# A change to a kernel

A Trainium2 kernel in raw Bass. Each change is traced through the code before it is run; then its result is given, and at the end why.

## The inputs

From the reference program:

~~~python
D_MODEL = 1024
BATCH = 1
SEQ = 512
DEPTH = 2
N_MIXERS = 2
ALPHA = (2 * DEPTH) ** 0.25
BETA = (8 * DEPTH) ** -0.25
LN_EPS = 1e-5
N_A = (DEPTH + 1) // 2
N_B = DEPTH // 2
D_FF = 2816
ML_HEADS = 4
ML_DQK = D_MODEL // (2 * ML_HEADS)
ML_DV = D_MODEL // ML_HEADS
ML_QK = ML_HEADS * ML_DQK
ML_PROJ = 2 * ML_QK + 2 * D_MODEL + 4 * ML_HEADS
CHUNK = 64
HEAD_DIM = 64
N_Q_HEADS = D_MODEL // HEAD_DIM
N_KV_HEADS = 4
GROUP = N_Q_HEADS // N_KV_HEADS
WINDOW = 128
BLOCK = 128
AT_PROJ = (N_Q_HEADS + 2 * N_KV_HEADS) * HEAD_DIM
MASK_VALUE = -1e30
HG_HEADS = 4
HG_DIM = 128
HG_WIDTH = HG_HEADS * HG_DIM
HG_CHUNK = 64
NSA_HEADS = 8
NSA_KV_HEADS = 2
NSA_GROUP = NSA_HEADS // NSA_KV_HEADS
NSA_DIM = 64
NSA_WIDTH = NSA_HEADS * NSA_DIM
NSA_KV_WIDTH = NSA_KV_HEADS * NSA_DIM
CMP_LEN = 32
CMP_STRIDE = 16
CMP_HIDDEN = 256
SLC_LEN = 64
SLC_TOP = 16
SLC_QBLOCK = 32
WINDOW_2 = 512
SWA_QBLOCK = 128
N_BRANCH = 3
MIX_WIDTH = HG_WIDTH + NSA_WIDTH
ROPE_THETA = 10000.0
def setup_inputs(seed=0):
    out = dict(first_inputs(seed))
    for name, value in second_inputs(seed + 1).items():
        if name != "x":
            out[name + "_2"] = value
    return out
def setup_inputs(seed=0):
    import zlib
    import numpy as np
    out = dict(_drawn_inputs(seed))
    spreads = {}
    factors = {'ml_norm_g': 8.0,
     'at_sink': 8.0,
     'hg_lb_logits_2': 8.0,
     'q_gain_2': 7.082,
     'k_gain_2': 7.718,
     'cmp_pe_k_2': 7.852}
    for name, (base, spread) in spreads.items():
        noise = np.random.default_rng([zlib.crc32(name.encode()), seed]).standard_normal(out[name].shape)
        drawn = base * np.exp(spread * noise) if base else spread * noise
        out[name] = __import__('jax').numpy.asarray(drawn.astype(out[name].dtype))
    for name, factor in factors.items():
        out[name] = (out[name] * factor).astype(out[name].dtype)
    return out
~~~

## The kernel

This version passes the check below. Parts that the changes do not touch are left out, as marked.

~~~python
from contextlib import ExitStack
import numpy as np
import concourse.bass as bass
from concourse import mybir
P = 128
T = 512
D = 1024
KD = D // P
FF = 2816
KF = FF // P
ALPHA = 4 ** 0.25
LN_EPS = 1e-5
RMS_EPS = 1e-6
NEG = -1e30
UT = 8
NRAW = 5
NW = 4
NLD = 4
AHEAD = 2
ALU = mybir.AluOpType
ACT = mybir.ActivationFunctionType
AX = mybir.AxisListType.X
F32 = mybir.dt.float32
F32R = mybir.dt.float32r
U32 = mybir.dt.uint32
V_LNG, V_LNB = 0, 48
V_EPS = 96
V_GB = 100
V_MNG = 104
V_SINK = 112
V_LB = 128
V_HGN = 144
V_QG, V_KG = 146, 148
V_NM, V_NF = 156, 172
V_N = 192
def lay_tables():
    p = np.arange(P)[:, None]
    f = np.arange(P)[None, :]
    one = np.ones((P, P), np.float32)
    causal = np.where(f >= p, 0.0, NEG)
    acausal = np.where(f <= p, 0.0, NEG)
    t = {"ident": (p == f), "mean1024": one / 1024}
    for h in (16, 8, 4, 2, 1):
        t[f"lv{h}"] = (p // (2 * h) == f // (2 * h)) & (p % (2 * h) < h) & (f % (2 * h) >= h)
    t["mean128"] = one / 128
    t["keep"] = np.broadcast_to((np.arange(T) % P != 0)[None, :], (P, T))
    t["le"] = acausal
    rot = np.zeros((P, P))
    for i in range(P):
        if i % 64 < 32:
            rot[i + 32, i] = -1.0
        else:
            rot[i - 32, i] = 1.0
    t["rot"] = rot
    t["mean64"] = (p // 64 == f // 64) / 64.0
    ends = np.arange(31) * 16 + 31
    tok = np.arange(4)[None, :, None] * P + p[:, :, None]
    seen = np.zeros((P, 4, 32), bool)
    seen[:, :, :31] = ends[None, None, :] <= tok
    t["cneg"] = np.where(seen, 0.0, NEG).reshape(P, P)
    t["cone"] = seen.reshape(P, P).astype(np.float32)
    half = 32
    freqs = np.float32(10000.0) ** (-np.arange(half, dtype=np.float32) / np.float32(half))
    ang = np.arange(T, dtype=np.float32)[None, :] * freqs[np.arange(P) % half][:, None]
    t["cos"] = np.cos(ang.astype(np.float32))
    t["sin"] = np.sin(ang.astype(np.float32))
    t["mle"] = acausal
    t["mge"] = causal
    t["one"] = one
    t["mean256"] = one / 256
    kj = np.arange(3 * P)[None, :]
    rel = p - kj + P
    t["dist"] = np.where(np.abs(rel) <= P, np.abs(rel), 1e30)
    return {k: np.ascontiguousarray(v, np.float32) for k, v in t.items()}
def table_spans():
    at, spans = 0, {}
    for k, v in lay_tables().items():
        spans[k] = (at, v.shape[1])
        at += v.shape[1]
    return spans, at
SPANS, TABLE_N = table_spans()
MARKS = []
class Queue:
    def __init__(self, sem):
        self.sem = sem
        self.n = 0
        self.items = []
        self.seen = {}
    def wait(self, waits):
        for w in waits:
            if w is None:
                continue
            if isinstance(w, (list, tuple)) and not (len(w) == 2 and isinstance(w[0], str)):
                self.wait(w)
                continue
            sem, value = w
            if self.seen.get(sem, 0) < value:
                self.seen[sem] = value
                self.items.append(("wait", sem, value))
    def put(self, fn, waits, signal=True):
        self.wait(waits)
        if not signal:
            self.items.append(("do", fn, None))
            return None
        self.n += 1
        self.items.append(("do", fn, self.sem))
        return (self.sem, self.n)
    def play(self, eng, sems):
        for kind, a, b in self.items:
            if kind == "wait":
                eng.wait_ge(sems[a], b)
            else:
                ins = a(eng)
                if b is not None:
                    ins.then_inc(sems[b], 1)
class Vec(Queue):
    def tt(self, out, a, b, op, *w):
        return self.put(lambda e: e.tensor_tensor(out, a, b, op), w)
    def ts(self, out, a, s1, op0, *w, s2=None, op1=None):
        if op1 is None:
            return self.put(lambda e: e.tensor_scalar(out, a, s1, None, op0), w)
        return self.put(lambda e: e.tensor_scalar(out, a, s1, s2, op0, op1), w)
    def stt(self, out, a, s, b, op0, op1, *w):
        return self.put(lambda e: e.scalar_tensor_tensor(out=out, in0=a, scalar=s, in1=b, op0=op0, op1=op1), w)
    def copy(self, out, a, *w):
        return self.put(lambda e: e.tensor_copy(out, a), w)
    def recip(self, out, a, *w):
        return self.put(lambda e: e.reciprocal(out, a), w)
    def scan(self, out, a, b, op0, op1, *w):
        return self.put(lambda e: e.tensor_tensor_scan(out, a, b, 0.0, op0, op1), w)
    def maxneg(self, out, a, *w):
        return self.put(lambda e: e.tensor_reduce(out, a, AX, ALU.max, negate=True), w)
    def pick(self, out, mask, a, *w):
        return self.put(lambda e: e.copy_predicated(out, mask, a), w)
    def fill(self, out, v, *w):
        return self.put(lambda e: e.memset(out, v), w)
class Act(Queue):
    def act(self, out, a, func, *w, scale=1.0, bias=0.0, total=None):
        if total is None:
            return self.put(lambda e: e.activation(out, a, func, bias=bias, scale=scale), w)
        return self.put(lambda e: e.activation(out, a, func, bias=bias, scale=scale, accum_out=total), w)
    def copy(self, out, a, *w):
        return self.put(lambda e: e.activation(out, a, ACT.Copy), w)
class Pe(Queue):
    def mm(self, out, l, r, start, stop, *w, signal=False):
        return self.put(lambda e: e.matmul(out, l, r, start=start, stop=stop), w, signal)
    def turn(self, out, a, ident, *w, signal=False):
        return self.put(lambda e: e.transpose(out, a, ident), w, signal)
class Buf:
    def __init__(self, ap):
        self.ap = ap
        self.free = []
def f32(ap):
    return ap.bitcast(F32)
def interleave(main, side, ratio):
    owed = 0.0
    for _ in main:
        owed += ratio
        while owed >= 1.0:
            owed -= 1.0
            if next(side, "end") == "end":
                owed = -1e9
    for _ in side:
        pass
def run_all(g):
    for _ in g:
        pass
def build(nc, xin, wst, vec, tab, mats_in, out, plan):
    with ExitStack() as ctx:
        def sem(name):
            return ctx.enter_context(nc.semaphore(name))
        def sb(name, shape, dt=F32, scope=ctx):
            return scope.enter_context(nc.sbuf_tensor(name, shape, dt))
        sems = {k: sem("s_" + k) for k in ("pe", "dve", "act", "pool", "out")}
        for i in range(NLD):
            sems[f"ld{i}"] = sem(f"s_ld{i}")
        for i in range(NRAW):
            sems[f"raw{i}"] = sem(f"s_raw{i}")
        pe, dve, act, pool = Pe("pe"), Vec("dve"), Act("act"), Vec("pool")
        sp = Queue("sp")
        ps = ctx.enter_context(nc.psum_tensor("ps", [P, 8, 512], F32))
        bank = [Buf(ps[:, i, :]) for i in range(8)]
        raw = [sb(f"raw{i}", [P, UT * P]) for i in range(NRAW)]
        whi = [sb(f"whi{i}", [P, UT * P], F32R) for i in range(NW)]
        wlo = [sb(f"wlo{i}", [P, UT * P], F32R) for i in range(NW)]
        xr = sb("xr", [P, KD, T])
        xh = sb("xh", [P, KD, T], F32R)
        xl = sb("xl", [P, KD, T], F32R)
        vc = sb("vc", [P, V_N])
        res = sb("res", [P, 2 * P])
        tmp = [Buf(sb(f"tmp{i}", [P, T])[:, :]) for i in range(5)]
        ident, mean1024 = res[:, 0:P], res[:, P:2 * P]
        def table(tile, first, last=None):
            a = SPANS[first][0]
            z = sum(SPANS[last or first])
            return load(tile, tab[:, a:z])
        loads = [0]
        def load(dst, src, *w):
            i, n = loads[0] % NLD, loads[0] // NLD
            loads[0] += 1
            sp.wait([w, (f"ld{i}", 16 * n) if n else None])
            sp.items.append(("dma", lambda e: e.dma_start(dst, src), f"ld{i}"))
            return (f"ld{i}", 16 * (n + 1))
        n_units = wst.shape[0]
        unit = [0]
        prepared = [0]
        ready = {}
        spent = {}
        rawfree = {}
        def prep(u):
            if u >= n_units:
                return
            r, s = u % NRAW, u % NW
            sp.wait([rawfree.get(u - NRAW)])
            sp.items.append(("dma", lambda e: e.dma_start(raw[r][:, :], wst[u, :, :]), f"raw{r}"))
            landed = (f"raw{r}", 16 * (u // NRAW + 1))
            prepared[0] = u + 1
            return landed
        landed = {}
        fetched = [0]
        def fetch(u):
            while fetched[0] <= u and fetched[0] < n_units:
                landed[fetched[0]] = prep(fetched[0])
                fetched[0] += 1
        split_n = [0]
        def split(u):
            while split_n[0] <= u and split_n[0] < n_units:
                v = split_n[0]
                fetch(v + NRAW - 1)
                r, s = v % NRAW, v % NW
                a = act.copy(whi[s][:, :], raw[r][:, :], landed[v], spent.get(v - NW))
                d = dve.tt(wlo[s][:, :], raw[r][:, :], f32(whi[s][:, :]), ALU.subtract, landed[v], a, spent.get(v - NW))
                ready[v] = [a, d]
                rawfree[v] = d
                split_n[0] += 1
        tile_n = [0]
        def gemm(kt, hi, lo, out, waits, *w, first=True, last=True, n=None):
            tok = None
            for k in range(kt):
                u, j = divmod(tile_n[0], UT)
                need = []
                if j == 0 or k == 0:
                    split(u + AHEAD)
                    need = ready[u]
                s = u % NW
                wh, wl = whi[s][:, j * P:(j + 1) * P], wlo[s][:, j * P:(j + 1) * P]
                a = first and k == 0
                b = last and k == kt - 1
                pe.mm(out, wh, hi(k), a, False, need, waits(k), *(w if k == 0 else ()))
                pe.mm(out, wh, lo(k), False, False)
                tok = pe.mm(out, wl, hi(k), False, b, signal=(j == UT - 1 or k == kt - 1))
                if j == UT - 1:
                    spent[u] = tok
                tile_n[0] += 1
                if k % UT in st["ticks"]:
                    tick()
            return tok
        def pair(b0, b1):
            u = tile_n[0] // UT
            split(u + 1 + AHEAD)
            toks = [None, None]
            for k in range(KD):
                for i, b in enumerate((b0, b1)):
                    s = (u + i) % NW
                    wh, wl = whi[s][:, k * P:(k + 1) * P], wlo[s][:, k * P:(k + 1) * P]
                    pe.mm(b.ap, wh, xh[:, k, :], k == 0, False, ready[u + i], st["x"][k], b.free)
                    pe.mm(b.ap, wh, xl[:, k, :], False, False)
                    toks[i] = pe.mm(b.ap, wl, xh[:, k, :], False, k == KD - 1, signal=(k == KD - 1))
                if k in st["ticks"]:
                    tick()
            spent[u], spent[u + 1] = toks
            tile_n[0] += 2 * UT
            st["xused"] = toks[1]
            tick()
            return toks
        pending = []
        def spawn(g, now=False):
            if now:
                next(g, None)
            pending.append(g)
        def tick():
            for g in list(pending):
                if next(g, "end") == "end":
                    pending.remove(g)
        def drain():
            while pending:
                tick()
        def take(free):
            while not free:
                yield
            return free.pop(0)
        st = {"xr": [None] * KD, "x": [[] for _ in range(KD)], "xused": None, "ticks": (3,)}
        rot = [0]
        def next_bank(k=4):
            b = bank[rot[0] % k]
            rot[0] += 1
            return b
        def xk(k):
            return st["x"][k]
        def project(b):
            t = gemm(KD, lambda k: xh[:, k, :], lambda k: xl[:, k, :], b.ap, xk, b.free)
            st["xused"] = t
            tick()
            return t
        xs = xin.rearrange("(k p) t -> p k t", p=P)
        fetch(0)
        xt = [load(xr[:, 0:4, :], xs[:, 0:4, :]), load(xr[:, 4:8, :], xs[:, 4:8, :])]
        fetch(1)
        c0 = [load(vc[:, :], vec), table(res[:, :], "ident", "mean1024")]
        for k in range(KD):
            a = act.copy(xh[:, k, :], xr[:, k, :], xt[k // 4])
            d = dve.tt(xl[:, k, :], xr[:, k, :], f32(xh[:, k, :]), ALU.subtract, a)
            st["x"][k] = [a, d]
            st["xr"][k] = d
            if k == 1:
                split(1)
        dve.wait([c0])
        act.wait([c0])
        pe.wait([c0])
        def prescale():
            for k in range(KD):
                st["xr"][k] = pool.ts(xr[:, k, :], xr[:, k, :], ALPHA, ALU.mult, st["xr"][k], s2=1.0, op1=ALU.mult)
        class Norm:
            def __init__(self, square):
                self.square = square
                self.acc = tmp[4]
                self.tok = None
            def add(self, k, t):
                z = xr[:, k, :]
                if self.square:
                    if k == 0:
                        self.tok = act.act(self.acc.ap, z, ACT.Square, t, self.acc.free)
                    else:
                        s = tmp[k % 2]
                        a = act.act(s.ap, z, ACT.Square, t, s.free)
                        self.tok = pool.tt(self.acc.ap, self.acc.ap, s.ap, ALU.add, a, self.tok)
                        s.free = [self.tok]
                elif k == 0:
                    self.tok = pool.put(lambda e: e.tensor_copy(self.acc.ap, z), [t, self.acc.free])
                else:
                    self.tok = pool.tt(self.acc.ap, self.acc.ap, z, ALU.add, t, self.tok)
        def layer_norm(nm, l, scale_next):
            b = next_bank()
            m = pe.mm(b.ap, mean1024, nm.acc.ap, True, True, nm.tok, b.free, signal=True)
            nm.acc.free = [m]
            b2 = next_bank()
            t = None
            dt = []
            for k in range(KD):
                d = dve.tt(xr[:, k, :], xr[:, k, :], b.ap, ALU.subtract, m, st["xr"][k])
                dt.append(d)
                s = tmp[k % 2]
                a = act.act(s.ap, xr[:, k, :], ACT.Square, d, s.free)
                t = pe.mm(b2.ap, mean1024, s.ap, k == 0, k == KD - 1, a, b2.free if k == 0 else None, signal=True)
                s.free = [t]
            b.free = [dt[-1]]
            sd, rc = tmp[2], tmp[3]
            a = act.act(sd.ap, b2.ap, ACT.Sqrt, t, sd.free, bias=vc[:, V_EPS:V_EPS + 1])
            b2.free = [a]
            r = dve.recip(rc.ap, sd.ap, a, rc.free)
            sd.free = [r]
            for k in range(KD):
                g, o = vc[:, V_LNG + 8 * l + k:V_LNG + 8 * l + k + 1], vc[:, V_LNB + 8 * l + k:V_LNB + 8 * l + k + 1]
                n = dve.tt(xr[:, k, :], xr[:, k, :], rc.ap, ALU.mult, r)
                a = act.act(xh[:, k, :], xr[:, k, :], ACT.Identity, n, st["xused"], scale=g, bias=o)
                y = dve.ts(xr[:, k, :], xr[:, k, :], g, ALU.mult, a, n, s2=o, op1=ALU.add)
                d = dve.tt(xl[:, k, :], xr[:, k, :], f32(xh[:, k, :]), ALU.subtract, y, st["xused"])
                st["x"][k] = [a, d]
                st["xr"][k] = d
            rc.free = [d]
            if scale_next:
                prescale()
        def rms_norm(nm, col):
            b = next_bank()
            m = pe.mm(b.ap, mean1024, nm.acc.ap, True, True, nm.tok, b.free, signal=True)
            nm.acc.free = [m]
            sd, rc = tmp[2], tmp[3]
            a = act.act(sd.ap, b.ap, ACT.Sqrt, m, sd.free, bias=vc[:, V_EPS + 1:V_EPS + 2])
            b.free = [a]
            r = dve.recip(rc.ap, sd.ap, a, rc.free)
            sd.free = [r]
            for k in range(KD):
                g = vc[:, col + k:col + k + 1]
                s = tmp[k % 2]
                n = dve.tt(s.ap, xr[:, k, :], rc.ap, ALU.mult, r, st["xr"][k], s.free)
                a = act.act(xh[:, k, :], s.ap, ACT.Copy, n, st["xused"], scale=g)
                d = dve.stt(xl[:, k, :], s.ap, g, f32(xh[:, k, :]), ALU.mult, ALU.subtract, a, n, st["xused"])
                s.free = [d]
                st["x"][k] = [a, d]
            rc.free = [d]
        def residual(k, b, t, by, nm):
            d = dve.stt(xr[:, k, :], b.ap, by, xr[:, k, :], ALU.mult, ALU.add, t, st["xr"][k])
            b.free = [d]
            st["xr"][k] = d
            if nm is not None:
                nm.add(k, d)
        mem_free = []
        def ffn(by, nm):
            scope = ExitStack()
            hh = sb(f"hh{unit[0]}", [P, KF, T], F32R, scope)
            hl = sb(f"hl{unit[0]}", [P, KF, T], F32R, scope)
            unit[0] += 1
            free = list(mem_free)
            hready = []
            for j in range(KF):
                bg, bu = next_bank(), next_bank()
                tg, tu = pair(bg, bu)
                s, h = tmp[j % 2], tmp[2 + j % 2]
                a = act.act(s.ap, bg.ap, ACT.Silu, tg, s.free)
                d = dve.tt(h.ap, s.ap, bu.ap, ALU.mult, a, tu, h.free)
                bg.free, bu.free, s.free = [a], [d], [d]
                a = act.copy(hh[:, j, :], h.ap, d, free)
                d = dve.tt(hl[:, j, :], h.ap, f32(hh[:, j, :]), ALU.subtract, a, free)
                h.free = [d]
                hready.append([a, d])
            for f in range(KD):
                b = next_bank()
                t = gemm(KF, lambda k: hh[:, k, :], lambda k: hl[:, k, :], b.ap, lambda k: hready[k], b.free)
                residual(f, b, t, by, nm)
            mem_free[:] = [t]
            scope.close()
        def out_proj(nm):
            bs = [next_bank(), next_bank()]
            for f, t in enumerate(pair(*bs)):
                residual(f, bs[f], t, 1.0, nm)
            for f in range(2, KD):
                b = next_bank()
                t = project(b)
                residual(f, b, t, 1.0, nm)
        def to_tokens(dst, src, b, *w):
            for i in range(4):
                t = pe.turn(b.ap[:, i * P:(i + 1) * P], src[:, i * P:(i + 1) * P], ident, *(list(w) + b.free if i == 0 else []), signal=(i == 3))
            c = dve.copy(dst, b.ap.rearrange("p (i f) -> p i f", i=4), t)
            b.free = [c]
            return t, c
        def mark(name):
            MARKS.append((name, sum(x[0] == "do" for x in pe.items)))
        def fence(last=None):
            if last is None:
                last = [(q.sem, q.n) for q in (pe, act, dve, pool) if q.n]
            for q in (pe, act, dve, pool, sp):
                q.wait(list(last))
        def col(c, n=1, rows=slice(0, P)):
            return vc[rows, c:c + n]
        def over(ap, n):
            return ap[:, None, :].broadcast_to([ap.shape[0], n, ap.shape[1]])
        def along(ap, n):
            return ap[:, :, None].broadcast_to([ap.shape[0], ap.shape[1], n])
        def zeros(places):
            for x in places:
                t = pool.fill(x, 0.0, (pool.sem, pool.n))
            return t
        def store_parts(k, src, *w):
            a = act.copy(xh[:, k, :], src, *w)
            d = dve.tt(xl[:, k, :], src, f32(xh[:, k, :]), ALU.subtract, a, *w)
            st["x"][k] = [a, d]
            return d
        def mlstm():
            fence(mem_free)
            scope = ExitStack()
            def bufs(name, n, shape):
                return [Buf(sb(f"m{name}{i}", shape, F32, scope)) for i in range(n)]
            qb, kb, vb = bufs("q", 2, [P, T]), bufs("k", 2, [P, T]), bufs("v", 2, [P, 4, 2 * P])
            og = sb("mo", [P, 8, T], F32, scope)
            hs = sb("mh", [P, 8, T], F32, scope)
            tb = sb("mtb", [P, 4 * P], F32, scope)
            le, ge, one, mean256 = (tb[:, i * P:(i + 1) * P] for i in range(4))
            ct = table(tb[:, :], "mle", "mean256")
            rows = [sb(f"mr{i}", [64, T], F32, scope) for i in range(3)]
            nM, nm, fx = (r[:, :] for r in rows)
            at = sb("mat", [P, 4 * 64], F32, scope)
            nb, nkb, eb = bufs("n", 2, [P, T]), bufs("nk", 2, [P, T]), bufs("e", 2, [P, T])
            wt, pt = bufs("w", 2, [P, T]), bufs("p", 2, [P, T])
            banks, temps = bank[2:8], tmp[0:5]
            done = {}
            st["ticks"] = (2, 5)
            def gates(b, t):
                four = []
                for _ in range(4):
                    four.append((yield from take(temps)))
                g, f, e1, e2 = (x.ap for x in four)
                a = act.act(g, b.ap, ACT.Identity, t, [x.free for x in four], bias=col(V_GB))
                b.free = [a]
                d = dve.copy(f[0:64, :], g[64:128, :], a)
                yield
                a = act.act(e1[0:64, :], f[0:64, :], ACT.Abs, d)
                a = act.act(e2[0:64, :], e1[0:64, :], ACT.Exp, a, scale=-1.0)
                d = dve.ts(e2[0:64, :], e2[0:64, :], 1.0, ALU.add, a)
                a = act.act(e1[0:64, :], e2[0:64, :], ACT.Ln, d)
                d = dve.stt(f[0:64, :], f[0:64, :], 0.0, e1[0:64, :], ALU.min, ALU.subtract, a)
                d1 = dve.fill(e2[0:64, :], 1.0)
                yield
                dve.scan(e1[0:32, :], e2[0:32, :], f[0:32, :], ALU.mult, ALU.add, d, d1)
                d = dve.scan(e1[32:64, ::-1], e2[32:64, :], f[32:64, ::-1], ALU.mult, ALU.add)
                d = dve.tt(fx, g[0:64, :], e1[0:64, :], ALU.subtract, d)
                dve.scan(f[0:32, :], fx[0:32, :], fx[0:32, :], ALU.max, ALU.max, d)
                d = dve.scan(f[32:64, ::-1], fx[32:64, ::-1], fx[32:64, ::-1], ALU.max, ALU.max)
                d = dve.ts(nM, f[0:64, :], -1.0, ALU.mult, d, s2=1.0, op1=ALU.mult)
                r = dve.tt(nm, nM, e1[0:64, :], ALU.subtract, d)
                for x in four:
                    x.free = [r]
# ... lines 502 to 505 left out
                for i in range(4):
                    t = pe.turn(b.ap[:, i * 64:(i + 1) * 64], fx[:, i * P:(i + 1) * P], ident[0:64, 0:64], r, b.free, signal=True)
                done["at"] = act.copy(at[:, :], b.ap[:, 0:256], t)
                b.free = [done["at"]]
                banks.append(b)
                done["rows"] = r
                spawn(bound(0, 0))
            def bound(h, r):
                n = 2 * h + r
                one_row = ident[0:64, 32 * r + h:32 * r + h + 1].broadcast_to([64, P])
                m, nk, e = nb[n % 2], nkb[n % 2], eb[n % 2]
                b = yield from take(banks)
# ... lines 518 to 523 left out
                banks.append(b)
                blocks = lambda x: x.rearrange("p (i f) -> p i f", i=4)
                d = dve.tt(blocks(nk.ap[:, :]), blocks(m.ap[:, :]), over(ge if r == 0 else le, 4), ALU.add, a, nk.free, ct)
                done["b", n] = (a, a2, d)
            def mix(h):
                need = [("q", h), ("k", h), ("v", h, 0), ("v", h, 1), "at"]
                while any(x not in done for x in need):
                    yield
                q, k, v = qb[h % 2], kb[h % 2], vb[h % 2]
                for r in range(2):
                    n = 2 * h + r
                    while ("b", n) not in done:
                        yield
                    if n < 7:
                        spawn(bound((n + 1) // 2, (n + 1) % 2))
                    a, a2, d = done["b", n]
                    m, e, nk = nb[n % 2], eb[n % 2], nkb[n % 2]
                    acc = None
                    for i, s in enumerate(range(4) if r == 0 else range(3, -1, -1)):
                        lo, hi = (s * P, T) if r == 0 else (0, (s + 1) * P)
                        b = yield from take(banks)
                        w, p = wt[i % 2], pt[i % 2]
                        t = pe.mm(b.ap[:, lo:hi], k.ap[:, s * P:(s + 1) * P], q.ap[:, lo:hi], True, True, b.free, done["q", h], done["k", h], signal=True)
                        bias = at[:, s * 64 + 32 * r + h:s * 64 + 32 * r + h + 1]
                        x = act.act(w.ap[:, s * P:(s + 1) * P], nk.ap[:, s * P:(s + 1) * P], ACT.Exp, d, done["at"], w.free, bias=bias)
                        olo, ohi = ((s + 1) * P, T) if r == 0 else (0, s * P)
                        if ohi > olo:
                            x = act.act(w.ap[:, olo:ohi], m.ap[:, olo:ohi], ACT.Exp, bias=bias)
                        y = dve.tt(p.ap[:, lo:hi], b.ap[:, lo:hi], w.ap[:, lo:hi], ALU.mult, x, t, p.free)
                        w.free = b.free = [y]
                        banks.append(b)
                        yield
                        if acc is None:
                            acc = []
                            for _ in range(3):
                                acc.append((yield from take(banks)))
                        for c in range(3):
                            l = one if c == 2 else v.ap[:, s, c * P:(c + 1) * P]
                            t = pe.mm(acc[c].ap[:, lo:hi], l, p.ap[:, lo:hi], i == 0, i == 3, y, ct, done["v", h, c % 2],
                                      acc[c].free if i == 0 else None, signal=(c == 2))
                        p.free = [t]
                    nk.free = m.free = [x]
                    if r == 1:
                        q.free = k.free = v.free = [t]
                    spawn(finish(h, r, acc, e, a2, t))
                    yield
            def finish(h, r, acc, e, a2, t):
                s1 = yield from take(temps)
                x = act.act(s1.ap, acc[2].ap, ACT.Abs, t, s1.free)
                acc[2].free = [x]
                banks.append(acc[2])
                y = dve.tt(s1.ap, s1.ap, e.ap[:, :], ALU.max, x, a2)
                e.free = [y]
                y = dve.recip(s1.ap, s1.ap, y)
                for c in range(2):
                    o = hs[:, 2 * h + c, :]
                    if r == 0:
                        y2 = dve.tt(o, acc[c].ap, s1.ap, ALU.mult, y)
                        done["h", 2 * h + c] = y2
                        acc[c].free = [y2]
                    else:
                        s = yield from take(temps)
                        y2 = dve.tt(s.ap, acc[c].ap, s1.ap, ALU.mult, y, s.free)
                        acc[c].free = [y2]
                        g = pool.tt(o, o, s.ap, ALU.add, y2, done["h", 2 * h + c])
                        s.free = [g]
                        temps.append(s)
# ... lines 591 to 594 left out
                yield
                banks.extend(acc[0:2])
                if r == 0:
                    return
                yield
                b = yield from take(banks)
                w = [done["h", 2 * h], done["h", 2 * h + 1]]
                pe.mm(b.ap, mean256, hs[:, 2 * h, :], True, False, w, b.free)
                t = pe.mm(b.ap, mean256, hs[:, 2 * h + 1, :], False, True, signal=True)
                ss = []
                for c in range(2):
                    d = dve.tt(hs[:, 2 * h + c, :], hs[:, 2 * h + c, :], b.ap, ALU.subtract, t)
                    s = yield from take(temps)
                    ss.append(s)
                    a = act.act(s.ap, hs[:, 2 * h + c, :], ACT.Square, d, s.free)
                b.free = [d]
                yield
                for c in range(2):
                    t = pe.mm(b.ap, mean256, ss[c].ap, c == 0, c == 1, a, b.free, signal=True)
                s, s2 = ss
                s2.free = [t]
                temps.append(s2)
# ... lines 617 to 624 left out
                temps.append(s)
            def copied(b, t, dst, scale, key):
                done[key] = act.act(dst.ap[:, :], b.ap, ACT.Copy, t, dst.free, scale=scale)
                b.free = [done[key]]
# ... lines 629 to 666 left out
        def window():
# ... lines 668 to 704 left out
            def first(n):
                t, i = units[n]
                j0, j1 = max(0, i - 1), min(3, i + 1)
                for g in range(2):
                    b = bank[2 * (n % 2) + g]
                    x = pe.mm(b.ap[:, 0:(j1 - j0 + 1) * P], q[:, t, i * P:(i + 1) * P],
                              kz[:, g, t // 4, j0 * P:(j1 + 1) * P], True, True, b.free, signal=True)
                stage[n] = x
            def second(n):
# ... lines 714 to 730 left out
                stage[n] = act.act(es, es, ACT.Exp, d2)
            def scale(n):
                t, i = units[n]
                w = (min(3, i + 1) - max(0, i - 1) + 1) * P
# ... lines 735 to 785 left out
        class Hgrn:
            def __init__(self, l, hres, scope, banks, temps):
                self.l, self.hres, self.banks, self.temps = l, hres, banks, temps
                def bufs(name, n, shape):
                    return [Buf(sb(f"h{name}{l}{i}", shape, F32, scope)) for i in range(n)]
                self.q, self.k, self.b = bufs("q", 2, [P, T]), bufs("k", 2, [P, T]), bufs("b", 2, [P, T])
                self.v = bufs("v", 2, [P, 4, P])
                self.x, self.qe, self.ke = bufs("x", 3, [P, T]), bufs("qe", 2, [P, T]), bufs("ke", 2, [P, T])
                self.ad, self.ao = bufs("ad", 2, [P, T]), bufs("ao", 1, [P, 6 * P])
                tb = sb(f"htb{l}", [P, 6 * P + T], F32, scope)
                self.lbs = lbs = sb(f"hlb{l}", [P, 48], F32, scope)
                self.ct = table(tb[:, :], "lv16", "keep")
                self.keep = tb[:, 6 * P:]
                self.mask = {h: tb[:, i * P:(i + 1) * P].bitcast(U32) for i, h in enumerate((16, 8, 4, 2, 1))}
                self.mask[0] = ident.bitcast(U32)
                self.mean128 = tb[:, 5 * P:6 * P]
                l0, l1 = col(V_LB, 4), col(V_LB + 4, 4)
                self.c = c = [lbs[:, 4 * i:4 * i + 4] for i in range(8)]
                d = dve.tt(c[0], l0, l1, ALU.max)
                d = dve.tt(c[1], l0, c[0], ALU.subtract, d)
                d = dve.tt(c[2], l1, c[0], ALU.subtract, d)
                a = act.act(lbs[:, 4:12], lbs[:, 4:12], ACT.Exp, d)
                d = dve.tt(c[3], c[1], c[2], ALU.add, a)
                d = dve.recip(c[3], c[3], d)
                d = dve.tt(c[4], c[1], c[3], ALU.mult, d)
                d = dve.tt(c[5], c[2], c[3], ALU.mult, d)
                d = dve.tt(c[5], c[4], c[5], ALU.add, d)
                d = dve.tt(c[6], c[4 + l], c[4], ALU.subtract, d)
                self.lb_ok = dve.ts(c[7], c[6], -1.0, ALU.mult, d, s2=1.0, op1=ALU.add)
                self.chain = [dve.fill(x.ap[:, :], 0.0) for x in self.ad]
                self.off = [None] * 4
                self.count = [0] * 4
                self.done = {}
            def project(self, h):
                q, k, bb, v = self.q[h % 2], self.k[h % 2], self.b[h % 2], self.v[h % 2]
                bs = [next_bank(2), next_bank(2)]
                ts = pair(*bs) if h == 0 else (project(bs[0]), project(bs[1]))
                b, t = bs[0], ts[0]
                a = act.act(q.ap[:, :], b.ap, ACT.Silu, t, q.free)
                self.done["q", h] = a
                b.free = [a]
                b, t = bs[1], ts[1]
                a = act.act(bb.ap[:, :], b.ap, ACT.Sigmoid, t, bb.free)
                b.free = [a]
                d = dve.ts(bb.ap[:, :], bb.ap[:, :], self.c[7][:, h:h + 1], ALU.mult, a, self.lb_ok, s2=self.c[6][:, h:h + 1], op1=ALU.add)
                self.done["k", h] = dve.ts(k.ap[:, :], bb.ap[:, :], -1.0, ALU.mult, d, k.free, s2=1.0, op1=ALU.add)
                b = next_bank(2)
                t = project(b)
                a = act.act(bb.ap[:, :], bb.ap[:, :], ACT.Ln, self.done["k", h])
                self.done["b", h] = dve.scan(bb.ap[:, :], self.keep, bb.ap[:, :], ALU.mult, ALU.add, a, self.ct)
                spawn(transposed(v, v.ap[:, :, :], b, t, self.banks, self.temps, self.done, ("v", h)), now=True)
                b = next_bank(2)
                t = project(b)
                self.done["g", h] = act.act(self.hres[:, h, :], b.ap, ACT.Silu, t)
                b.free = [self.done["g", h]]
                spawn(self.mix(h))
# ... lines 842 to 902 left out
            def between(self, h, x, x2):
# ... lines 904 to 923 left out
                K = lambda i: ek.ap[:, i * P:(i + 1) * P]
                Q = lambda i: qq.ap[:, i * P:(i + 1) * P]
# ... lines 926 to 987 left out
            def __init__(self, l, scope, early, banks, temps):
                self.l, self.banks, self.temps = l, banks, temps
                self.q = sb(f"nq{l}", [P, 4, T], F32, scope)
                self.kz = sb(f"nk{l}", [P, 2, 2, T], F32, scope)
                self.vt = sb(f"nv{l}", [P, 2, 4, P], F32, scope)
                tb = sb(f"ntb{l}", [P, 5 * P + 2 * T], F32, scope)
                self.mats = sb(f"nm{l}", [P, 2, 160], F32, scope)
                self.kc = sb(f"nkc{l}", [P, 2, 32], F32, scope)
                self.zero = zeros([x for g in range(2) for x in (self.kz[64 - 64 * g:128 - 64 * g, g, :, :], self.kc[64 - 64 * g:128 - 64 * g, g, :])])
                self.vcm = sb(f"nvc{l}", [32, P], F32, scope)
                self.gt = sb(f"ng{l}", [P, 4, 24], F32, scope)
                self.st1 = sb(f"ns{l}", [P, 80], F32, scope)
                self.le, self.rotm, self.mean64, self.cneg, self.cone = (tb[:, i * P:(i + 1) * P] for i in range(5))
                self.ct = [table(tb[:, :], "le", "sin"), load(self.mats[:, :, :], mats_in[l].rearrange("c p n -> p c n"))]
                self.cos, self.sin = tb[:, 5 * P:5 * P + T], tb[:, 5 * P + T:]
                self.xx = sb(f"nx{l}", [P, 16, 62], F32, early)
                self.xxh = sb(f"nxh{l}", [P, 16, 62], F32R, early)
                self.xxl = sb(f"nxl{l}", [P, 16, 62], F32R, early)
                self.hid = sb(f"nh{l}", [P, 2, 62], F32, early)
                self.cc = sb(f"nc{l}", [P, 2, T], F32, early)
                self.qg = dve.ts(self.st1[:, 0:1], col(V_QG + l), 0.125, ALU.mult, s2=1.0, op1=ALU.mult)
                self.done = {}
# ... lines 1010 to 1057 left out
            def plain(self, c):
                b = next_bank(2)
                t = project(b)
                self.done["c", c] = act.copy(self.cc[:, c, :], b.ap, t)
                b.free = [self.done["c", c]]
            def key(self, c):
                b = next_bank(2)
                t = project(b)
                spawn(self.freed(b, [self.kz[64 * g:64 * g + 64, g, c, :] for g in range(2)], col(V_KG + 4 * self.l + 1 + c), t, ("k", c)), now=True)
            def query(self, c):
                b = next_bank(2)
                t = project(b)
                spawn(self.freed(b, self.q[:, c, :], self.st1[:, 0:1], t, ("q", c)), now=True)
            def freed(self, b, dst, gain, t, key):
                s = yield from take(self.temps)
                a = act.copy(s.ap, b.ap, t, s.free)
                b.free = [a]
                yield from self.head_norm(dst, s.ap, gain, self.cos, self.sin, T, a, s, self.temps, key)
            def value(self, c):
                b = next_bank(2)
                t = project(b)
                spawn(transposed(Buf(None), self.vt[:, c, :, :], b, t, self.banks, self.temps, self.done, ("v", c)), now=True)
            def gates(self):
                b = next_bank(2)
                t = project(b)
                spawn(self.gate_task(b, t), now=True)
# ... lines 1084 to 1135 left out
        def attend(o, scope):
# ... lines 1137 to 1180 left out
            def first(n):
                t, g, i = units[n]
                for br in range(2):
                    b = bank[2 * (n % 2) + br]
                    stage[n] = pe.mm(b.ap[:, 0:(i + 1) * P], q[:, t, i * P:(i + 1) * P],
                                     kz[:, g, br, 0:(i + 1) * P], True, True, b.free, signal=True)
            def second(n):
# ... lines 1188 to 1200 left out
                stage[n] = a
            def scale(n):
                t, g, i = units[n]
                head = t + 4 * g
# ... lines 1205 to 1336 left out
        for k in range(KD):
            sp.wait([st["xr"][k]])
            sp.items.append(("dma", lambda e, k=k: e.dma_start(outs[:, k, :], xr[:, k, :]), "out"))
        sp.items.append(("wait", "out", 16 * KD))
        block = ctx.enter_context(nc.Block())
        @block.sync
        def _(e):
            for kind, a, b in sp.items:
                if kind == "wait":
                    e.wait_ge(sems[a], b)
                else:
                    a(e).then_inc(sems[b], 16)
        @block.tensor
        def _(e):
            pe.play(e, sems)
        @block.vector
        def _(e):
            dve.play(e, sems)
        @block.scalar
        def _(e):
            act.play(e, sems)
        @block.gpsimd
        def _(e):
            pool.play(e, sems)
PLAN = [("scale",), ("ffn_ln", 0, True), ("mlstm", 1), ("ffn_ln", 2, True), ("ffn_ln", 3, True), ("window", 4),
# ... lines 1362 to 1372 left out
def head_pairs(order, dim=64):
    return np.concatenate([np.arange(h * dim, (h + 1) * dim) for h in order])
WIN_ORDER = [h for t in range(8) for h in ((t % 4) + 8 * (t // 4), (t % 4) + 4 + 8 * (t // 4))]
NSA_ORDER = [h for t in range(4) for h in (t, 4 + t)]
def stream(inp, plan):
    parts = []
    def ffn(w_in, w_out):
        w = columns(w_in).reshape(2, KF, KD, P, P)
        parts.append(w.transpose(1, 0, 2, 3, 4).reshape(-1, P, P))
        parts.append(columns(w_out))
# ... lines 1383 to 1386 left out
        elif step[0] in ("ffn_rms", "ffn_end"):
# ... lines 1388 to 1420 left out
def vectors(inp):
    v = np.zeros((P, V_N), np.float32)
    def put(at, a):
        a = np.asarray(a).reshape(-1, P)
        v[:, at:at + a.shape[0]] = a.T
# ... lines 1426 to 1433 left out
    for l in range(2):
        put(V_LB + 4 * l, inp["hg_lb_logits_2"][l])
        v[:, V_HGN + l] = inp["hg_gnorm_2"][l]
        v[:, V_QG + l] = np.tile(inp["q_gain_2"][l], 2)
        for b in range(3):
            v[:, V_KG + 4 * l + b] = np.tile(inp["k_gain_2"][l, b], 2)
# ... lines 1440 to 1442 left out
def small_mats(inp):
    m = np.zeros((2, 2, P, 32 + 128), np.float32)
    for l in range(2):
        for i, n in enumerate("kv"):
            m[l, i, :, :32] = np.tile(inp[f"cmp_pe_{n}_2"][l].T, (2, 1))
            m[l, i, :, 32:] = inp[f"cmp_w2_{n}_2"][l].reshape(2, P, 64).transpose(1, 0, 2).reshape(P, 128)
    return m
def arrange(inp, plan, x):
    t = lay_tables()
    return {
        "in_x": np.ascontiguousarray(np.asarray(x).reshape(T, D).T),
        "in_w": stream(inp, plan),
        "in_vec": vectors(inp),
        "in_tab": np.concatenate([t[k] for k in SPANS], axis=1),
        "in_mat": small_mats(inp),
    }
def kernel(**inputs):
# ... lines 1460 to 1466 left out
    args = [nc.dram_tensor(k, a.shape, _mybir.dt.float32, kind="ExternalInput").ap() for k, a in arrays.items()]
    args.append(nc.dram_tensor("out_0", [D, T], _mybir.dt.float32, kind="ExternalOutput").ap())
# ... lines 1469 to 1472 left out
~~~

## The check

Each version is built for the chip and then run in the instruction-level simulator with its race detector on. The run must end, and the outputs must be finite and agree with the reference within bounds. A version can fail by a data race, a semaphore race, a deadlock, NaN or inf, wrong values, a read of memory that it has not written, or a refusal by the build. The simulator fills memory that was never written with NaN and refuses most reads of bytes that still belong to an earlier tile.

## Change 1, to the kernel above

~~~diff
--- before.py
+++ after.py
@@ -16,6 +16,7 @@
 NRAW = 5
 NW = 4
 NLD = 4
+NC = 5
 AHEAD = 2
 ALU = mybir.AluOpType
 ACT = mybir.ActivationFunctionType
@@ -39,7 +40,7 @@
     one = np.ones((P, P), np.float32)
     causal = np.where(f >= p, 0.0, NEG)
     acausal = np.where(f <= p, 0.0, NEG)
-    t = {"ident": (p == f), "mean1024": one / 1024}
+    t = {"ident": (p == f), "mean1024": one / 1024, "mean640": one / (NC * P)}
     for h in (16, 8, 4, 2, 1):
         t[f"lv{h}"] = (p // (2 * h) == f // (2 * h)) & (p % (2 * h) < h) & (f % (2 * h) >= h)
     t["mean128"] = one / 128
@@ -187,9 +188,9 @@
         xh = sb("xh", [P, KD, T], F32R)
         xl = sb("xl", [P, KD, T], F32R)
         vc = sb("vc", [P, V_N])
-        res = sb("res", [P, 2 * P])
+        res = sb("res", [P, 3 * P])
         tmp = [Buf(sb(f"tmp{i}", [P, T])[:, :]) for i in range(5)]
-        ident, mean1024 = res[:, 0:P], res[:, P:2 * P]
+        ident, mean1024, mean640 = (res[:, i * P:(i + 1) * P] for i in range(3))
         def table(tile, first, last=None):
             a = SPANS[first][0]
             z = sum(SPANS[last or first])
@@ -306,7 +307,7 @@
         fetch(0)
         xt = [load(xr[:, 0:4, :], xs[:, 0:4, :]), load(xr[:, 4:8, :], xs[:, 4:8, :])]
         fetch(1)
-        c0 = [load(vc[:, :], vec), table(res[:, :], "ident", "mean1024")]
+        c0 = [load(vc[:, :], vec), table(res[:, :], "ident", "mean640")]
         for k in range(KD):
             a = act.copy(xh[:, k, :], xr[:, k, :], xt[k // 4])
             d = dve.tt(xl[:, k, :], xr[:, k, :], f32(xh[:, k, :]), ALU.subtract, a)
@@ -323,70 +324,128 @@
         class Norm:
             def __init__(self, square):
                 self.square = square
-                self.acc = tmp[4]
-                self.tok = None
+                self.acc, self.sq = tmp[4], tmp[3]
+                self.tok = self.sqt = None
+                self.b, self.b5, self.b6 = bank[4], bank[5], bank[6]
+                self.centred = False
+            def squared(self, k, t):
+                z = xr[:, k, :]
+                if self.sqt is None:
+                    self.sqt = act.act(self.sq.ap, z, ACT.Square, t, self.sq.free)
+                else:
+                    s = tmp[k % 2]
+                    a = act.act(s.ap, z, ACT.Square, t, s.free)
+                    self.sqt = pool.tt(self.sq.ap, self.sq.ap, s.ap, ALU.add, a, self.sqt)
+                    s.free = [self.sqt]
             def add(self, k, t):
                 z = xr[:, k, :]
                 if self.square:
+                    if k < KD - 1:
+                        self.squared(k, t)
+                elif k < NC:
                     if k == 0:
-                        self.tok = act.act(self.acc.ap, z, ACT.Square, t, self.acc.free)
+                        self.tok = pool.put(lambda e: e.tensor_copy(self.acc.ap, z), [t, self.acc.free])
                     else:
-                        s = tmp[k % 2]
-                        a = act.act(s.ap, z, ACT.Square, t, s.free)
-                        self.tok = pool.tt(self.acc.ap, self.acc.ap, s.ap, ALU.add, a, self.tok)
-                        s.free = [self.tok]
-                elif k == 0:
-                    self.tok = pool.put(lambda e: e.tensor_copy(self.acc.ap, z), [t, self.acc.free])
+                        self.tok = pool.tt(self.acc.ap, self.acc.ap, z, ALU.add, t, self.tok)
+                    if k == NC - 1:
+                        spawn(self.centre())
                 else:
-                    self.tok = pool.tt(self.acc.ap, self.acc.ap, z, ALU.add, t, self.tok)
+                    assert self.centred
+                    self.rest.append(t)
+                    if k < KD - 1:
+                        self.squared(k, t)
+                        spawn(self.summed(k, t))
+                if k == KD - 2:
+                    act.act(vc[:, V_N - 1:V_N], col(V_EPS), ACT.Sqrt)
+                    spawn(self.gathered())
+            def centre(self):
+                yield
+                m = pe.mm(self.b.ap, mean640, self.acc.ap, True, True, self.tok, self.b.free, signal=True)
+                self.acc.free = [m]
+                self.centred = True
+                self.rest = []
+                for k in range(KD):
+                    d = st["xr"][k] = dve.tt(xr[:, k, :], xr[:, k, :], self.b.ap, ALU.subtract, m, st["xr"][k])
+                    if k < NC:
+                        self.squared(k, d)
+                self.b.free = [d]
+            def summed(self, k, t):
+                pe.mm(self.b6.ap, mean1024, xr[:, k, :], k == NC, False, t, self.b6.free)
+                yield
+            def gathered(self):
+                yield
+                pe.mm(self.b5.ap, mean1024, self.sq.ap, True, False, self.sqt, self.b5.free)
         def layer_norm(nm, l, scale_next):
-            b = next_bank()
-            m = pe.mm(b.ap, mean1024, nm.acc.ap, True, True, nm.tok, b.free, signal=True)
-            nm.acc.free = [m]
-            b2 = next_bank()
-            t = None
-            dt = []
-            for k in range(KD):
-                d = dve.tt(xr[:, k, :], xr[:, k, :], b.ap, ALU.subtract, m, st["xr"][k])
-                dt.append(d)
-                s = tmp[k % 2]
-                a = act.act(s.ap, xr[:, k, :], ACT.Square, d, s.free)
-                t = pe.mm(b2.ap, mean1024, s.ap, k == 0, k == KD - 1, a, b2.free if k == 0 else None, signal=True)
-                s.free = [t]
-            b.free = [dt[-1]]
-            sd, rc = tmp[2], tmp[3]
-            a = act.act(sd.ap, b2.ap, ACT.Sqrt, t, sd.free, bias=vc[:, V_EPS:V_EPS + 1])
-            b2.free = [a]
-            r = dve.recip(rc.ap, sd.ap, a, rc.free)
-            sd.free = [r]
+            drain()
+            last = KD - 1
+            t = st["xr"][last]
+            s, e2, rc, b5, b6 = tmp[0], tmp[2], tmp[3], nm.b5, nm.b6
+            m6 = pe.mm(b6.ap, mean1024, xr[:, last, :], False, True, t, signal=True)
+            a = act.act(s.ap, xr[:, last, :], ACT.Square, t, s.free)
+            m5 = pe.mm(b5.ap, mean1024, s.ap, False, True, a, signal=True)
+            s.free = [m5]
+            e = a = act.act(e2.ap, b6.ap, ACT.Square, m6, e2.free)
+            cen = [None] * KD
+            def centre(k):
+                cen[k] = dve.tt(xr[:, k, :], xr[:, k, :], b6.ap, ALU.subtract, m6, e, st["xr"][k])
+            centre(0)
+            d = dve.tt(rc.ap, b5.ap, e2.ap, ALU.subtract, a, m5)
+            b5.free = e2.free = [d]
+            a = act.act(e2.ap, rc.ap, ACT.Sqrt, d, bias=vc[:, V_EPS:V_EPS + 1])
+            centre(1)
+            r = dve.recip(rc.ap, e2.ap, a)
+            e2.free = [r]
             for k in range(KD):
                 g, o = vc[:, V_LNG + 8 * l + k:V_LNG + 8 * l + k + 1], vc[:, V_LNB + 8 * l + k:V_LNB + 8 * l + k + 1]
-                n = dve.tt(xr[:, k, :], xr[:, k, :], rc.ap, ALU.mult, r)
-                a = act.act(xh[:, k, :], xr[:, k, :], ACT.Identity, n, st["xused"], scale=g, bias=o)
-                y = dve.ts(xr[:, k, :], xr[:, k, :], g, ALU.mult, a, n, s2=o, op1=ALU.add)
-                d = dve.tt(xl[:, k, :], xr[:, k, :], f32(xh[:, k, :]), ALU.subtract, y, st["xused"])
-                st["x"][k] = [a, d]
-                st["xr"][k] = d
-            rc.free = [d]
+                if cen[k] is None:
+                    centre(k)
+                s = tmp[k % 2]
+                n = dve.tt(s.ap, xr[:, k, :], rc.ap, ALU.mult, r, cen[k], s.free)
+                a = act.act(xh[:, k, :], s.ap, ACT.Identity, n, st["xused"], scale=g, bias=o)
+                if k < 2:
+                    y = dve.ts(xr[:, k, :], s.ap, g, ALU.mult, n, s2=o, op1=ALU.add)
+                else:
+                    y = pool.ts(xr[:, k, :], s.ap, g, ALU.mult, n, s2=o, op1=ALU.add)
+                s.free = [a, y]
+                st["x"][k] = [a]
+                cen[k] = (a, y)
+                if k:
+                    low(k - 1, cen)
+            low(last, cen)
+            b6.free = [n]
+            rc.free = [n]
             if scale_next:
                 prescale()
-        def rms_norm(nm, col):
-            b = next_bank()
-            m = pe.mm(b.ap, mean1024, nm.acc.ap, True, True, nm.tok, b.free, signal=True)
-            nm.acc.free = [m]
-            sd, rc = tmp[2], tmp[3]
-            a = act.act(sd.ap, b.ap, ACT.Sqrt, m, sd.free, bias=vc[:, V_EPS + 1:V_EPS + 2])
-            b.free = [a]
-            r = dve.recip(rc.ap, sd.ap, a, rc.free)
+        def low(k, cen):
+            a, y = cen[k]
+            d = dve.tt(xl[:, k, :], xr[:, k, :], f32(xh[:, k, :]), ALU.subtract, y, a, st["xused"])
+            st["x"][k] = [a, d]
+            st["xr"][k] = d
+        def rms_norm(nm, c):
+            drain()
+            last = KD - 1
+            t = st["xr"][last]
+            s, sd, rc, b5 = tmp[0], tmp[2], tmp[3], nm.b5
+            a = act.act(s.ap, xr[:, last, :], ACT.Square, t, s.free)
+            m = pe.mm(b5.ap, mean1024, s.ap, False, True, a, signal=True)
+            s.free = [m]
+            a = act.act(sd.ap, b5.ap, ACT.Sqrt, m, sd.free, bias=vc[:, V_EPS + 1:V_EPS + 2])
+            b5.free = [a]
+            r = dve.recip(rc.ap, sd.ap, a, m)
             sd.free = [r]
-            for k in range(KD):
-                g = vc[:, col + k:col + k + 1]
-                s = tmp[k % 2]
-                n = dve.tt(s.ap, xr[:, k, :], rc.ap, ALU.mult, r, st["xr"][k], s.free)
-                a = act.act(xh[:, k, :], s.ap, ACT.Copy, n, st["xused"], scale=g)
-                d = dve.stt(xl[:, k, :], s.ap, g, f32(xh[:, k, :]), ALU.mult, ALU.subtract, a, n, st["xused"])
-                s.free = [d]
-                st["x"][k] = [a, d]
+            prev = None
+            for k in range(KD + 1):
+                if k < KD:
+                    g = vc[:, c + k:c + k + 1]
+                    s = tmp[k % 2]
+                    n = dve.tt(s.ap, xr[:, k, :], rc.ap, ALU.mult, r, st["xr"][k], s.free)
+                    a = act.act(xh[:, k, :], s.ap, ACT.Copy, n, st["xused"], scale=g)
+                if prev is not None:
+                    j, ps_, pg, pa = prev
+                    d = dve.stt(xl[:, j, :], ps_.ap, pg, f32(xh[:, j, :]), ALU.mult, ALU.subtract, pa, st["xused"])
+                    ps_.free = [d]
+                    st["x"][j] = [pa, d]
+                prev = (k, s, g, a)
             rc.free = [d]
         def residual(k, b, t, by, nm):
             d = dve.stt(xr[:, k, :], b.ap, by, xr[:, k, :], ALU.mult, ALU.add, t, st["xr"][k])
@@ -413,20 +472,25 @@
                 d = dve.tt(hl[:, j, :], h.ap, f32(hh[:, j, :]), ALU.subtract, a, free)
                 h.free = [d]
                 hready.append([a, d])
+            if nm is not None:
+                st["ticks"] = (1, 3, 5)
             for f in range(KD):
                 b = next_bank()
                 t = gemm(KF, lambda k: hh[:, k, :], lambda k: hl[:, k, :], b.ap, lambda k: hready[k], b.free)
                 residual(f, b, t, by, nm)
+            st["ticks"] = (3,)
             mem_free[:] = [t]
             scope.close()
         def out_proj(nm):
             bs = [next_bank(), next_bank()]
             for f, t in enumerate(pair(*bs)):
                 residual(f, bs[f], t, 1.0, nm)
+            st["ticks"] = (1, 3, 5)
             for f in range(2, KD):
                 b = next_bank()
                 t = project(b)
                 residual(f, b, t, 1.0, nm)
+            st["ticks"] = (3,)
         def to_tokens(dst, src, b, *w):
             for i in range(4):
                 t = pe.turn(b.ap[:, i * P:(i + 1) * P], src[:, i * P:(i + 1) * P], ident, *(list(w) + b.free if i == 0 else []), signal=(i == 3))
~~~

### Trace

1. The hunks, in order.
- `NC = 5`.
- Table `mean640` = 1/640 after `mean1024`; later `SPANS` shift by 128 columns.
- `res` grows to `[P, 3 * P]` and is loaded "ident".."mean640".
- `Norm`: `acc`=`tmp[4]`, `sq`=`tmp[3]`; banks 4, 5, 6; new `squared`, `centre`, `summed`, `gathered`; a dummy Sqrt into `vc[:, 191:192]`.
- `layer_norm`: closes the groups in banks 6 and 5; variance = b5 − b6²; `y` on GpSimd for k ≥ 2; new `low`.
- `rms_norm`: closes bank 5; `xl` lags by one k.
- `ffn`, `out_proj`: `st["ticks"] = (1, 3, 5)` during the output loop.

2. Tables. `table` takes `a = 0`, `z = 256 + 128 = 384`, equal to `3 * P`. Other loads go by name through `SPANS`, and `arrange` concatenates in the same order. Growth is 512 bytes a partition.

3. Does `assert self.centred` hold? `add(4)` spawns `centre`, which yields once. In `out_proj`, f=5 ticks at k=1 (the yield) and k=3 (the body); `add(5)` follows. In `ffn`, f=5 has ticks at k=1, 3, 5, 9, and so on. The assertion holds and `self.rest` exists.

4. Arithmetic. `centre` subtracts c, the mean of 640 features, from all eight blocks. For k=5..7 this precedes `residual`, which adds `b.ap * by` to `xr` and waits on the updated `st["xr"][k]`. So every block holds z − c. Blocks 0..4 sum to zero, so bank 6 = (sum of blocks 5, 6, 7)/1024 is the mean of z − c. Bank 5 is `sq` (k=0..6) plus the square of k=7, over 1024. The difference b5 − b6² is the variance, and b6² is small beside it, so the Sqrt argument stays positive. The values agree.

5. PSUM flags. Bank 6: `k == NC` starts at k=5; k=6 and k=7 accumulate. Bank 5: `gathered` starts, the norm adds. `next_bank()` rotates over banks 0..3 only, so no projection clears these bits. `summed(5)` runs at the first tick of f=6, `summed(6)` at the first tick of f=7, `gathered` at the second.

6. Earlier users of banks 4..6 in the mixers. Each first write waits on `self.b.free`, `self.b5.free` or `self.b6.free`. The ends of `mlstm`, `window` and `attend` are left out.

7. Two engines on one bank. ScalarE reads bank 6 in `e`; the VectorE `centre(k)` lists `e` as a wait. Bank 5 is read only by `d` in `layer_norm`, after `m5`, and only by the Sqrt in `rms_norm`, after `m`. `b6.free = [n]`: `n` of k=7 waits on `cen[7]`, the last read. No collision arises.

8. `Norm.centre` overwrites `xr[:, k]` for k<5, which GpSimd read into `acc`. The subtraction waits on `m`, and `m` waits on `self.tok`, the end of the chained adds. That chain closes it.

9. First write of `sq`: waits on `self.sq.free`, read when `squared` runs. In `ffn`, `tmp[3]` is `h` for odd j and `h.free = [d]` was set at j=21. `tmp[k % 2].free` chains through `s.free = [self.sqt]`. In `layer_norm`, `tmp[0].free` is the add of k=6.

10. `layer_norm`'s `centre(k)` overwrites `xr[:, k]`, read by ScalarE squares and by TensorE in `summed`. For k=0 the waits are `m6`, `e`. `e` is on ScalarE and is issued after the squares of k=0..7 (the k=7 Square is put just before `e`). The Trainium skill, "PSUM — Partial Sum Buffer", gives the ScalarE queue as strict FIFO and has matmuls complete in program order. So `e` follows all squares, and `m6` follows the unsignalled `summed` matmuls. For k=0..6 there is also a full chain: square, `sqt`, `gathered`, `m5`, `d`.

11. `rc` = `tmp[3]` = `sq`. `d` writes it after `m5`, which is later on TensorE than the `gathered` matmul that reads `sq`. In `rms_norm`, `dve.recip(rc.ap, sd.ap, a, m)` is ordered likewise. The Sqrt writes `e2` after `d` read it; `r` writes `rc` after waiting on that Sqrt.

12. Output loop. k=0: `n` writes `tmp[0]` after `s.free = [m5]`, reads `xr` after `cen[0]`. `y` overwrites `xr[:, 0]` after `n`. k=2: `n` waits `[a, y]` of k=0; `y` is on GpSimd with SBUF operands only and waits on `n`. `low(k)` waits `y`, `a`, `xused`. k=7: `low(6)`, then `low(7)`. `prescale` waits on `st["xr"][k]`. `xused` in `out_proj` is the last `project` token.

13. `rms_norm` lag. k=2 writes `tmp[0]`; the `stt` for j=0 was put in trip k=1 and set `ps_.free`, so `n` waits on it. Trip k=8 skips the first block and finishes j=7. Banks and temps are consistent.

14. The dummy `act.act(vc[:, V_N - 1:V_N], col(V_EPS), ACT.Sqrt)`. The first write follows `act.wait([c0])`. Column 191 lies past `V_NF` + 16 = 188, so no printed reader touches it. It carries no wait, and its token is dropped. Does anything order it against the same write of the previous norm? Both are on ScalarE. The dummy raises `act` to some n; later instructions of ScalarE wait on VectorE and TensorE tokens that themselves waited on `act` counts above n. Example: `m5` waits on the k=7 Square, issued later; `d` waits on `m5`; the Sqrt waits on `d`. The next dummy is issued after that wait, so the two writes are ordered through the chain.

15. The same dummy against whole-tile reads of `vc`: the printed readers use `col(...)` slices only. `col` is defined later in `build` but before any `add` runs. The argument is the epsilon column that the Sqrt bias uses; `vectors` is partly left out.

16. Extra ticks. `drain()` at the head of each norm runs whatever is pending, and TensorE instructions inserted inside a `gemm` target other banks. Deadlock? `centre`'s matmul waits on GpSimd `tok` of k=4, which depends on `residual(4)` and on matmuls already issued. `gathered` waits on `sqt` of k=6, dependent on f=6 only. `split` puts copies on ScalarE and VectorE that wait on `spent[v - 4]`, earlier on TensorE than the inserted matmul, or else queued behind it without a return edge. No cycle forms.

17. `acc.free = [m]` guards the next `tensor_copy` into `tmp[4]`. In square mode `tmp[4]` is untouched. Callers of `rms_norm` and the creation of `Norm` are left out; the rename `col` to `c` matters only to a keyword call.

18. Weighing. No printed line shows a fault certain on any schedule. The riskiest new access is the overwrite of `xr[:, 7]` by `centre(7)` against the ScalarE Square of k=7; it is closed by the waits on `e` and, through `d`, on `m5`. Next is the reuse of `tmp[3]` as `sq` and `rc`, closed by `m5`. A race through a left-out mixer ending remains possible. The forecast is a pass.

Verdict before the run: it passes the check (chance of passing: 77 in 100).

### Result

The version passed the check.

## Why change 1 passed

A near version failed with a data race:

~~~text
PsumBankConflict: PSUM bank conflict (core 0): Activation READ(ps) and the earlier DVE READ(ps) both use PSUM bank 6, partitions 0-31, and nothing orders them: the earlier instruction is DVE instruction #137 and engine Activation is only synchronized with DVE instructions through #136.
Prior Instruction I-18407 : DVE TensorTensor wait:S[s_pe]>=74 out=[dt.float32@xr_set:[[4096, 128], [1, 512]]] in=[dt.float32@xr_set:[[4096, 128], [1, 512]], dt.float32@ps_set+3072:[[4096, 128], [1, 512]]] op=AluOpType.subtract  update:S[s_dve]++1
[cut]
~~~

From that version to this one:

~~~diff
--- before.py
+++ after.py
@@ -385,8 +385,8 @@
             m5 = pe.mm(b5.ap, mean1024, s.ap, False, True, a, signal=True)
             s.free = [m5]
-            a = act.act(e2.ap, b6.ap, ACT.Square, m6, e2.free)
+            e = a = act.act(e2.ap, b6.ap, ACT.Square, m6, e2.free)
             cen = [None] * KD
             def centre(k):
-                cen[k] = dve.tt(xr[:, k, :], xr[:, k, :], b6.ap, ALU.subtract, m6, st["xr"][k])
+                cen[k] = dve.tt(xr[:, k, :], xr[:, k, :], b6.ap, ALU.subtract, m6, e, st["xr"][k])
             centre(0)
             d = dve.tt(rc.ap, b5.ap, e2.ap, ALU.subtract, a, m5)
~~~

The weakest place is PSUM bank 6 in `layer_norm`. Once `m6` closes the group, two engines read that bank: ScalarE in `act.act(e2.ap, b6.ap, ACT.Square, m6, e2.free)` and VectorE in `centre(k)`. Both are released by `m6`, so `m6` alone does not order them.

The rule comes from the Trainium skill, "PSUM — Partial Sum Buffer": two engines on one bank and quadrant at once raise `PSUM_COLLISION`, reads against reads included, and colliding readers mostly get wrong data. The message agrees with it.

In the near version `centre` waited on `m6, st["xr"][k]` only. I-18407 fits `centre(0)`: a subtract into `xr` with no offset, reading `ps_set+3072`, which is 6 × 512, with a wait on `s_pe` alone. The Activation read is cut from the message; it is likely the Square into `e2`, the one ScalarE read of `b6.ap` in `layer_norm`.

This version keeps that token as `e` and adds it to the waits of `centre`. VectorE waits for `e` before `centre(0)`, and the other seven reads of bank 6 stand behind that wait in its queue. The kernel before the change needed no such wait: `b` was read by VectorE alone and `b2` by ScalarE alone. On the chip: not run.

The trace in hindsight. The forecast was right. Step 7 decided it: it saw the ScalarE read of bank 6 and the wait on `e` in `centre(k)`. Step 18 ranked `xr[:, 7]` and `tmp[3]` as riskiest and did not name bank 6.

Step 10 is false in one place: "For k=0..6 there is also a full chain: ... `m5`, `d`". `centre(0)` is put before `d`, so that chain covers k=1..6; k=0 is covered by `gathered`, then `m6`.

Step 15 is wrong that the printed readers use `col(...)` slices only: the norms also slice `vc` directly, as in `vc[:, V_EPS:V_EPS + 1]`; none of these slices takes column 191. Step 16 is wrong that `gathered` depends on f=6 only: the chained adds into `sq` tie it to blocks 0..5 too, whose matmuls were all issued earlier, so no cycle follows.

Steps 6, 15 and 17 rested on left-out lines, and the width 16 in step 14 was a guess. The pass settles, for the simulator, the mixer endings, column 191 and the rename to `c`.

To carry over. When a change gives one PSUM bank and quadrant a reader on ScalarE and a reader on VectorE, check that one is ordered after the other, for example by a wait on the other's token; a shared wait on the producing matmul leaves the two reads unordered.
